# A change to a kernel

A Trainium2 kernel in raw Bass. Each change is traced through the code before it is run; then its result is given, and at the end why.

## The inputs

From the reference program:

~~~python
D_MODEL = 1024
BATCH = 1
SEQ = 256
DEPTH = 1
DEC_BATCH = 8
DEC_SEQ = 8
PAST_LEN = 256
PAGE_SIZE = 128
PLE_DIM = 256
BRANCH_WIDTH = D_MODEL
A_WIDTH = BRANCH_WIDTH
A_GROUPS = 4
A_GROUP_WIDTH = A_WIDTH // A_GROUPS
CHUNK = 128
N_HEADS = 16
HEAD_DIM = BRANCH_WIDTH // N_HEADS
N_KV_HEADS = 4
HEADS_PER_KV = N_HEADS // N_KV_HEADS
CMP_LEN = 32
CMP_STRIDE = 16
CMP_HIDDEN = 256
SEL_LEN = 64
SEL_TOP = 16
SEL_QBLOCK = 64
WINDOW = 512
WIN_QBLOCK = 128
N_BUCKETS = 32
MAX_DISTANCE = 128
N_GROUPS = 4
EXPERTS_PER_GROUP = 8
N_EXPERTS = N_GROUPS * EXPERTS_PER_GROUP
TOP_K = 2
D_EXPERT = 512
MOE_BLOCK = 128
N_KV_SLOTS = 6
N_CACHE_SLOTS = 4
KV_COLS = N_KV_SLOTS * N_KV_HEADS * HEAD_DIM
NSA_GATE_COLS = 3 * N_HEADS
MERGE_GATE_COLS = 2 * D_MODEL
SPLIT_POINTS = (A_WIDTH, 2 * A_WIDTH, 2 * A_WIDTH + BRANCH_WIDTH,
                2 * A_WIDTH + BRANCH_WIDTH + KV_COLS,
                2 * A_WIDTH + BRANCH_WIDTH + KV_COLS + NSA_GATE_COLS)
EPS = 1e-6
NEG = -1e30
~~~

The reference program's inputs, by name, type and shape:

~~~text
x_prompt: float32 [1, 256, 1024]
x_sample: float32 [8, 8, 1024]
cache_kv: float32 [1, 21, 128, 4, 4, 64]
state_win_kv: float32 [1, 8, 256, 2, 4, 64]
page_table: int32 [8, 2]
p_prompt: float32 [1, 1, 256, 256]
p_sample: float32 [1, 8, 8, 256]
rel_bias: float32 [32, 16]
norm_mix: float32 [1, 1024]
w_in: float32 [1, 1024, 6704]
v_norm: float32 [1, 1024]
w_spatial: float32 [1, 4, 128, 128]
b_spatial: float32 [1, 4, 128]
pe_cmp: float32 [1, 2, 32, 64]
w_phi1: float32 [1, 2, 2048, 256]
w_phi2: float32 [1, 2, 256, 64]
w_branch: float32 [1, 2, 1024, 1024]
w_out: float32 [1, 1024, 1024]
norm_ffn: float32 [1, 1024]
w_router_group: float32 [1, 1024, 4]
b_router_group: float32 [1, 4]
w_router_expert: float32 [1, 1024, 32]
b_router_expert: float32 [1, 32]
w_exp_gate: float32 [1, 32, 1024, 512]
w_exp_up: float32 [1, 32, 1024, 512]
w_exp_down: float32 [1, 32, 512, 1024]
norm_ple: float32 [1, 1024]
w_ple_gate: float32 [1, 1024, 1024]
w_ple_proj: float32 [1, 256, 1024]
final_norm: float32 [1024]
~~~

## The kernel

This version passes the check below. Parts that the changes do not touch are left out, as marked.

~~~python
from contextlib import ExitStack
import numpy as np
import concourse.bass as bass
from concourse import mybir
F32 = mybir.dt.float32
I32 = mybir.dt.int32
U32 = mybir.dt.uint32
ALU = mybir.AluOpType
ACT = mybir.ActivationFunctionType
AX = mybir.AxisListType
D = 1024
KT = D // 128
NP, NS, NB = 256, 64, 8
NQ = NS // NB
N = NP + NS
PAST = 256
H, G, HPG, DH = 16, 4, 4, 64
# ... lines 18 to 29 left out
TILES = ((0, 128), (128, 128), (256, 64))
# ... lines 31 to 57 left out
    big = half + (np.log(nf / half) / np.float32(np.log(MAX_DISTANCE / half)) * half).astype(np.int32)
    bucket = np.where(n < half, n, np.minimum(big, BUCKETS - 1))
    hot = np.zeros((BUCKETS + 1, TABN), np.float32)
    hot[bucket, np.arange(TABN)] = dist >= 0
    hot[BUCKETS] = dist < 0
    other = np.where(np.arange(NB)[:, None] == s[None, :] // NQ, 0.0, NEG).astype(np.float32)
    return c, hot, other
def psum_plan():
    jobs = [("cols", 1)]
    jobs += [(("hT", k), 1) for k in range(KT)]
    jobs += [(("kv", 0, 0), 1), ("rs", 1), (("kv", 0, 1), 1), (("kv", 0, 2), 2), ("tab", 1)]
    jobs += [(("kv", c, s), 1 + (s == 2)) for c in (1, 2) for s in range(3)]
    jobs += [("gates", 3), ("ktn", 1)]
    jobs += [(("xt", s, kv), 1) for s in range(NSEQ) for kv in range(2)]
    jobs += [(("h1", kv, hid, half), 1 + (half == 1) + (kv == 1)) for kv in range(2) for hid in range(2) for half in (1, 0)]
    jobs += [(("kc", half), 2) for half in range(2)] + [(("ktp", 0), 1), (("ktp", 1), 1), ("vcs", 1), ("vcp", 1)]
    jobs += [(("q", m), 2) for m in range(KT)]
    jobs += [(("v", 0, 0), 1)] + [(("sc", qt), 2) for qt in range(2)] + [("scs", 1)]
    jobs += [(("pct", 0), 1), (("pct", 1), 1), ("pcts", 1)]
    before, jobs = jobs, []
# ... lines 78 to 83 stand in the diff
            jobs.append((("o", i - 3), 1))
    for b in range(NB + 1):
        if b < NB:
            jobs += [(("ktb", b, 0), 1), (("ktb", b, 1), 1)]
        if b >= 2:
            jobs += [(("ot", b - 2), 2)]
        if b >= 1:
            jobs += [(("pts", b - 1, 0), 2), (("pts", b - 1, 1), 2)]
        if b < NB:
            jobs += [(("ss", b), 1), (("sn", b), 1)]
        if b >= 1:
            jobs += [(("os", b - 1), 1)]
    jobs += [(("ot", NB - 1), 2)]
    attention, jobs = jobs, []
    between = [(("v", c, t), 1 + (t == 2)) for c in range(2) for t in range(3)][1:] + [(("gm", m), 1) for m in range(2 * KT)]
    between += [(("u", m), 1) for m in range(2)]
    jobs += [("ws", 1)] + [(("u", m), 1) for m in (2, 3)] + [("wss", 1)] + [(("u", m), 1) for m in range(4, KT)]
    jobs += [(("mx", m), 2) for m in range(KT)]
    jobs += [(("br", j, m), 1) for j in range(2) for m in range(KT)]
    jobs += [(("ppT", k), 1) for k in range(2)]
    jobs += [(("xo", 0, 0), 1), (("xo", 1, 0), 1), (("xo", 0, 2), 2), (("hT2", 0, 0), 1), (("hT2", 0, 1), 1), (("xo", 1, 2), 2)]
    jobs += [(("router", 0), 1), (("xo", 0, 1), 1), (("hT2", 2, 0), 1), (("hT2", 2, 1), 1), (("router", 2), 1)]
    jobs += [(("xo", 1, 1), 1), (("hT2", 1, 0), 1), (("hT2", 1, 1), 1), (("router", 1), 1)]
    proj = [("rank", 1)] + [(("pp", c, t), 1) for t in range(2) for c in range(2)] + [(("pp", 2), 1)]
    sums = [(("cb", t, c), 1) for t in range(2) for c in range(2)] + [(("cb", 2), 2)]
# ... lines 109 to 120 left out
    assign(jobs, range(8))
# ... lines 122 to 137 left out
def build(nc, x_prompt, x_sample, cache_kv, state_win_kv, page_table, p_prompt, p_sample, rel_bias,
# ... lines 139 to 148 left out
    with ExitStack() as ctx:
# ... lines 150 to 155 left out
        ps = ctx.enter_context(nc.psum_tensor("ps", [128, 8, 512], F32))
# ... lines 157 to 169 left out
        obT = reg_o[:, 0:2560].rearrange("p (m n) -> p m n", m=KT)
# ... lines 171 to 181 left out
        reg_v = sb("reg_v", [128, 12 * DH])
        vcs = reg_v[:, 0:8 * DH].rearrange("p (a d) -> p a d", a=8)
        vcp = reg_v[:, 8 * DH:12 * DH].rearrange("p (a d) -> p a d", a=G)
# ... lines 185 to 189 left out
        obT_flat = obT[:, :, :].rearrange("p m n -> p (m n)")
# ... lines 191 to 215 left out
        kvp = reg_k[:, 1024:3072].rearrange("p (l s n) -> p l s n", l=2, s=2)
# ... lines 217 to 220 left out
        wsT = reg_k[:, 3840:4352].rearrange("p (g n) -> p g n", g=4)
        wssT = reg_k[:, 4352:4608].rearrange("p (g n) -> p g n", g=4)
# ... lines 223 to 240 left out
        p_turned = [early[:, 6144:6656], early[:, 6656:7680]]
        gain_v = reg_kt[:, :]
        pct = reg_pc[:, :].rearrange("p (q g n) -> p q g n", q=2, g=G)
# ... lines 244 to 312 left out
        def filled(eng, job):
            bank, full, _, _ = plan[job]
            eng.wait_ge(bank_full[bank], full)
            return ps[:, bank, :]
        def release(ins, job):
            ins.then_inc(bank_read[plan[job][0]], 1)
        def evacuated(eng, job):
            bank, _, _, read = plan[job]
            eng.wait_ge(bank_read[bank], read)
# ... lines 322 to 337 left out
        def _(sp):
# ... lines 339 to 431 left out
            sp.dma_start(pp_rows[NP:N, :].rearrange("r (c n) -> c r n", c=2), pp_rows_sb[2]).then_inc(pp_out, 16)
# ... lines 433 to 439 left out
            def load_part(part, done, sems):
                sp.wait_ge(done, 1)
                for j in range(2):
                    src = exp_src[j][0, 3].rearrange("(p m) n -> p (m n)", p=128)
                    cols_ = slice(2048 * part, 2048 * part + 2048)
# ... lines 445 to 475 left out
            for t, (t0, rows) in enumerate(TILES):
                sp.dma_start(pp[0:rows, t, :], pp_rows[t0:t0 + rows, :]).then_inc(pp_in, 16)
# ... lines 478 to 488 left out
        def _(pe):
            def begin(job):
                bank, _, read, _ = plan[job]
                if read:
                    pe.wait_ge(bank_read[bank], read)
                return ps[:, bank, :]
            def finish(ins, job):
                ins.then_inc(bank_full[plan[job][0]], 1)
            def x_part(k, t):
                t0, rows = TILES[t]
                out = begin(("hT", k)) if t == 0 else ps[:, plan[("hT", k)][0], :]
                return pe.transpose(out[:, t0:t0 + rows], x[0:rows, t, 128 * k:128 * k + 128], ident[0:rows, 0:rows])
# ... lines 501 to 508 left out
            def turned_tile(t):
                t0, rows = TILES[t]
                for half in range(2):
                    pe.wait_ge(x2_done, 2 * t + half + 1)
                    out = begin(("hT3", t, half))
                    for k in range(4):
                        c0 = 512 * half + 128 * k
                        last = pe.transpose(out[:, rows * k:rows * k + rows], x[0:rows, t, c0:c0 + 128], ident[0:rows, 0:rows])
# ... lines 517 to 523 left out
            def projected_sample():
                out = begin(("pp", 2))
                for k in range(2):
                    for c in range(2):
                        last = pe.matmul(out[64 * c:64 * c + 64, :], pT[:, k, NP:N], w_proj[k][:, 512 * c:512 * c + 512],
# ... lines 529 to 557 left out
            def by_token(job, stationary, w, t, n_k=KT, cols_=slice(0, 512)):
                t0, rows = TILES[t]
                out = begin(job)
                for k in range(n_k):
                    if rows == 64 and n_k == KT:
                        last = two_halves(out, stationary[:, k, t0:t0 + rows], w[:, k, cols_], k)
                    else:
                        last = pe.matmul(out[0:rows, 0:512], stationary[:, k, t0:t0 + rows], w[:, k, cols_],
# ... lines 566 to 589 left out
            for c in range(3):
                w = slots[0][:, 0:4096].rearrange("p (k n) -> p k n", k=8) if c == 0 else chunk_k(("kv", c))
                for s in range(3):
                    out = begin(("kv", c, s))
                    rows = (128, 128, 64)[s]
                    for k in range(KT):
# ... lines 596 to 599 left out
                        if s == 2:
                            last = two_halves(out, hT[:, k, NP:N], w[:, k, :], k)
                        else:
                            last = pe.matmul(out[0:rows, :], hT[:, k, s:NP:2] if c == 0 else hT[:, k, 128 * s:128 * s + 128], w[:, k, :],
                                             start=(k == 0), stop=(k == KT - 1))
                    finish(last, ("kv", c, s))
                    if (c, s) == (0, 0):
# ... lines 607 to 609 left out
                        for t, (t0, n) in enumerate(TILES):
                            pe.matmul(out[:, t0:t0 + n], cst[0:n, K_UP + 127:K_UP + 128].broadcast_to([n, 128]),
# ... lines 612 to 627 left out
            for t, (t0, rows) in enumerate(TILES):
                for k in range(KT):
                    last = pe.matmul(out[0:rows, 48 * t:48 * t + 48], hT[:, k, t0:t0 + rows], wgn[:, k, :],
# ... lines 631 to 677 left out
            for half in range(2):
                out = begin(("kc", half))
                for hid in range(2):
                    last = pe.matmul(out[0:DH, 0:18 * NC], w2[:, 0, hid, :],
# ... lines 682 to 684 left out
            for gp in range(2):
                out = begin(("ktp", gp))
                for s in range(2):
                    for l in range(2):
                        last = pe.transpose(out[:, (2 * s + l) * 128:(2 * s + l) * 128 + 128],
                                            kvp[:, l, s, 128 * gp:128 * gp + 128], ident)
# ... lines 691 to 694 left out
            for job, first, n in (("vcs", 0, 8), ("vcp", 8, 4)):
                out = begin(job)
                for blk in range(n):
                    r = 4 * (first + blk)
                    for hid in range(2):
                        last = pe.matmul(out[:, DH * blk:DH * blk + DH],
# ... lines 701 to 708 left out
            def v_part(n):
                c, t, k = n // 24, n // 8 % 3, n % 8
                t0, rows = TILES[t]
# ... lines 712 to 716 left out
                if t == 2:
                    ins = two_halves(out, hT[:, k, NP:N], w, k)
                else:
                    ins = pe.matmul(out, hT[:, k, t0:t0 + rows], w, start=(k == 0), stop=(k == KT - 1))
# ... lines 721 to 743 left out
            for qt in range(2):
                pe.wait_ge(pc_ready, qt + 1)
                out = begin(("pct", qt))
# ... lines 747 to 749 left out
                finish(last, ("pct", qt))
# ... lines 751 to 761 left out
            def gm_parts(first, count):
                for n in range(first, first + count):
# ... lines 764 to 768 left out
                    c0 = 512 * k + 128 * (m % 4)
                    ins = pe.matmul(ps[:, plan[("gm", m)][0], 0:N], slots[chunk_count(("gm", c))[0]][:, c0:c0 + 128],
# ... lines 771 to 773 left out
            def u_parts(first, count):
                for n in range(first, first + count):
                    m, k = n // 8, n % 8
                    if n == 0:
                        chunk(pe, ("u", 0))
                    if k == 0:
                        begin(("u", m))
                    c0 = 512 * k + 128 * m
                    ins = pe.matmul(ps[:, plan[("u", m)][0], 0:N], slots[chunk_count(("u", 0))[0]][:, c0:c0 + 128],
                                    hT[:, k, :], start=(k == 0), stop=(k == 7))
                    if k == 7:
                        finish(ins, ("u", m))
            evacuated(pe, ("ktp", 0))
            evacuated(pe, ("ktp", 1))
            evacuated(pe, "vcp")
            evacuated(pe, ("pct", 0))
            evacuated(pe, ("pct", 1))
            for i in range(19):
                if i < 16:
                    j, pair, hh, qt, w_ = unit(i)
                    for a in range(2):
# ... lines 795 to 800 stand in the diff
                    v_part(first)
                if 2 <= i <= 17:
                    j, pair, hh, qt, w_ = unit(i - 2)
                    pe.wait_ge(p_ready, i - 1)
                    for n in range(qt + 1):
                        out = begin(("pt", i - 2, n))
                        for part in range(4):
                            c0 = 512 * n + 128 * part
                            last = pe.transpose(out[:, 128 * part:128 * part + 128], p_ring[(i - 2) % 3][:, c0:c0 + 128], ident)
                        finish(last, ("pt", i - 2, n))
                if fill:
                    v_part(first + 1)
                if i >= 3:
                    j, pair, hh, qt, w_ = unit(i - 3)
                    for n in range(qt + 1):
                        evacuated(pe, ("pt", i - 3, n))
                    out = begin(("o", i - 3))
                    n_kt = qt + 1
                    for s in range(2):
# ... lines 820 to 831 stand in the diff
                out = begin(("ot", c))
                finish(pe.transpose(out[0:DH, 0:128], o_rows[c % 2], ident), ("ot", c))
            evacuated(pe, "ktn")
            evacuated(pe, "vcs")
            evacuated(pe, "pcts")
            for b in range(NB + 1):
                if b < NB:
                    pe.wait_ge(keys_in[b % 2], 48 * (b // 2 + 1))
                    for gp in range(2):
                        out = begin(("ktb", b, gp))
                        for s, stage in enumerate((slc_in, win_in)):
                            for l in range(2):
                                last = pe.transpose(out[:, (2 * s + l) * 128:(2 * s + l) * 128 + 128],
                                                    stage[b % 2][:, l, 128 * gp:128 * gp + 128], ident)
                        finish(last, ("ktb", b, gp))
                    gm_parts(16 * b, 4)
                if b >= 2:
                    turn_sample(b - 2)
                if b == NB:
                    u_parts(0, 8)
# ... lines 852 to 877 left out
                if b >= 1:
# ... lines 879 to 887 left out
                    for n, (keys, col, values) in enumerate(parts):
                        for g in range(G):
                            pe.matmul(out[32 * g:32 * g + 32, 0:DH], pts[c % 2][keys, col + 32 * g:col + 32 * g + 32],
                                      values[:, DH * g:DH * g + DH], start=(n == 0), stop=False)
                    for g in range(G):
                        last = pe.matmul(out[32 * g:32 * g + 32, 0:DH], pcts[r:r + 32, c // 4, 32 * g:32 * g + 32],
                                         vcs[r:r + 32, 2 * g + c // 4, :], start=False, stop=True)
                    finish(last, ("os", c))
                if b == NB:
                    u_parts(12, 4)
            turn_sample(NB - 1)
            pe.wait_ge(ws_in_s, 16)
            out = begin("ws")
            for g in range(4):
                last = pe.transpose(out[:, 128 * g:128 * g + 128], ws_in[:, g, :], ident)
            finish(last, "ws")
            for c in range(2):
                w = chunk_k(("u", c))
                for m in range(2 if c == 0 else 0, 4):
                    by_channel(("u", 4 * c + m), w, m, hT)
                if c == 0:
                    evacuated(pe, "ws")
                    out = begin("wss")
                    finish(pe.matmul(out[0:64, 0:256], cst[0:NQ, K_REP:K_REP + 64],
                                     wsT[0:NQ, :, 0:NQ].unsqueeze(2).broadcast_to([NQ, 4, NB, NQ]), start=True, stop=True), "wss")
            evacuated(pe, "wss")
            pe.wait_ge(v_ready, 3)
            for m in range(KT):
# ... lines 916 to 923 stand in the diff
            for j in range(2):
                for c in range(2):
                    w = chunk_k(("br", j, c))
                    for m in range(4):
                        by_channel(("br", j, 4 * c + m), w, m, uT if j == 0 else obT, "mx" if (j, c, m) == (0, 0, 0) else None)
            pe.wait_ge(p_in_s, 32)
            for k in range(2):
                out = begin(("ppT", k))
                for t, (t0, rows) in enumerate(TILES):
                    last = pe.transpose(out[:, t0:t0 + rows], p_in[0:rows, t, 128 * k:128 * k + 128], ident[0:rows, 0:rows])
                finish(last, ("ppT", k))
            def mixed_out(c, t, ks=range(KT)):
                t0, rows = TILES[t]
                w = chunk_k(("xo", c))
                if ks[0] == 0:
                    begin(("xo", c, t))
                out = ps[:, plan[("xo", c, t)][0], :]
                for k in ks:
                    if (c, t) == (0, 0):
                        pe.wait_ge(normed, k + 1)
                    if t == 2:
                        last = two_halves(out, mergedT[:, k, t0:t0 + rows], w[:, k, :], k)
                    else:
                        last = pe.matmul(out, mergedT[:, k, t0:t0 + rows], w[:, k, :], start=(k == 0), stop=(k == KT - 1))
                if ks[-1] == KT - 1:
                    finish(last, ("xo", c, t))
            def turned_half(t, half):
                t0, rows = TILES[t]
                pe.wait_ge(x1_done, 2 * (0, 2, 1)[t] + half + 1)
                out = begin(("hT2", t, half))
                for k in range(4):
                    c0 = 512 * half + 128 * k
                    last = pe.transpose(out[:, rows * k:rows * k + rows], x[0:rows, t, c0:c0 + 128], ident[0:rows, 0:rows])
                finish(last, ("hT2", t, half))
            def routed(t, half):
                t0, rows = TILES[t]
# ... lines 960 to 963 left out
                for k in range(4 * half, 4 * half + 4):
                    last = pe.matmul(out[0:rows, 0:40], hT[:, k, t0:t0 + rows], wr[:, k, :],
# ... lines 966 to 1007 left out
            def gather(bufs, out, s_ready, count, s_done):
# ... lines 1009 to 1013 left out
                for c in range(2):
                    c0 = 512 * c
                    pe.matmul(out[64 * c:64 * c + 64, 0:256], bufs[0:64, 2, :], xn2[0:64, 2, c0:c0 + 256], start=False, stop=True)
                    last = pe.matmul(ps[64 * c:64 * c + 64, 6, 256:512], bufs[64:128, 2, :], xn2[64:128, 2, c0 + 256:c0 + 512],
# ... lines 1018 to 1024 left out
            def turn_sel(i, bank):
                pe.wait_ge(selw_ready, i + 1)
                for t, (t0, rows) in enumerate(TILES):
                    last = pe.transpose(ps[:, bank, t0:t0 + rows], selw[0:rows, t, :], ident[0:rows, 0:rows])
                last.then_inc(sel_turned, 1)
            def gate_up(w_gate, w_up, xb, out, halfway=None):
                ws_ = [w.rearrange("p (k n) -> p k n", k=8) for w in (w_gate, w_up)]
                for k in range(KT):
                    for part in range(2):
                        last = pe.matmul(out[64 * part:64 * part + 64, :], xb[:, k, :], ws_[part][:, k, :],
# ... lines 1035 to 1179 left out
        def _(act):
# ... lines 1181 to 1207 left out
            for k in range(1, KT, 2):
                src = filled(act, ("hT", k))
                release(act.activation(hT[:, k, :], src[:, 0:N], ACT.Copy, scale=cols[:, k:k + 1]), ("hT", k))
# ... lines 1211 to 1214 left out
            release(act.activation(kvc[:, :, :, 1, :], src.rearrange("p (s g d) -> p s g d", s=2, g=G), ACT.Copy, scale=rtok[:, 1:2]), ("kv", 0, 1))
            for c in (1, 2):
                src = filled(act, ("kv", c, 1))
                release(act.activation(kvp[:, 1, c - 1, :], src, ACT.Copy, scale=stat[:, 0, 3, 1:2]), ("kv", c, 1))
            src = filled(act, "gates")
            for t, (t0, n) in enumerate(TILES):
                release(act.activation(gates[0:n, t, :], src[0:n, 48 * t:48 * t + 48], ACT.Sigmoid, scale=stat[0:n, 0, 3, t:t + 1]), "gates")
            for s in range(NSEQ):
                src = filled(act, ("xt", s, 1))
                release(act.activation(xt[:, 1, :, s:s + 3 * NSEQ + 1:NSEQ, :], src.rearrange("p (g c j) -> p j g c", g=G, j=8), ACT.Copy), ("xt", s, 1))
# ... lines 1225 to 1243 left out
            release(act.activation(kT[1].rearrange("p s n -> p (s n)"), src, ACT.Copy), ("ktp", 1))
            act.wait_ge(qs_zero, 1)
            for m in range(KT):
                src = filled(act, ("q", m))
                g, hh = m // 2, 2 * (m % 2) + 1
                base = 64 * (g % 2)
                act.activation(qT[base:base + 64, 4 * (g // 2) + hh, :], src[64:128, 0:N], ACT.Copy, scale=0.125)
                release(act.activation(qs[base:base + 64, :, g, hh * NQ:hh * NQ + NQ],
                                       src[64:128, NP:N].rearrange("p (b t) -> p b t", b=NB), ACT.Copy, scale=0.125), ("q", m))
            def copy_v(n):
# ... lines 1254 to 1256 left out
                if t == 2:
                    for half in range(2):
                        c0 = 512 * c + 256 * half
                        release(act.activation(v[t][0:64, c0:c0 + 256], src[64 * half:64 * half + 64, 0:256], ACT.Copy), ("v", c, t))
                else:
                    release(act.activation(v[t][0:rows, 512 * c:512 * c + 512], src[0:rows, :], ACT.Copy), ("v", c, t))
            for n in range(3):
                act.wait_ge(csub, n + 1)
                if n < 2:
                    c = 7 if n == 0 else NC
                    act.activation(scm[:, :, 0:c], scm[:, :, 0:c], ACT.Exp).then_inc(cexp, 1)
                else:
                    act.activation(scm[:, 0:NB, :], scm[:, 0:NB, :], ACT.Exp).then_inc(cexp, 1)
            copy_v(0)
            copy_v(1)
            def copy_gm(m):
                src = filled(act, ("gm", m))
                release(act.activation(gmT[m // KT][:, m % KT, :], src[:, 0:N], ACT.Copy), ("gm", m))
            for i in range(18):
                if i < 16:
                    w_, o = 128 * (i % 2 + 1), 48 + 16 * (i % 3)
                    for a in range(2):
                        evacuated(act, ("s", i, a))
                        for s in range(2):
                            n = 2 * a + s
                            p_ = p_ring[i % 3][:, w_ * n:w_ * n + w_]
# ... lines 1283 to 1288 stand in the diff
                        if i >= 4:
                            filled(act, ("o", i - 4))
                        release(act.activation(p_turned[i % 2][:, 512 * n:512 * n + 512], src, ACT.Copy), ("pt", i - 2, n))
                if i in (4, 8, 12):
                    copy_v(i // 4 + 1)
            copy_v(5)
            evacuated(act, ("s", 15, 1))
            for b in range(NB + 1):
                if b < NB:
                    src = filled(act, ("ktb", b, 1))
                    if b >= 2:
                        filled(act, ("ss", b - 2))
                    release(act.activation(ktb[b % 2][:, 1].rearrange("p s l t -> p (s l t)"), src, ACT.Copy), ("ktb", b, 1))
                if b >= 1:
                    src = filled(act, ("pts", b - 1, 0))
                    if b >= 3:
                        filled(act, ("os", b - 3))
                    else:
                        filled(act, ("o", 15))
                    release(act.activation(pts[(b - 1) % 2][:, 0:256], src[:, 0:256], ACT.Copy), ("pts", b - 1, 0))
                    release(act.activation(pts[(b - 1) % 2][0:64, 256:384], src[0:64, 256:384], ACT.Copy), ("pts", b - 1, 0))
# ... lines 1310 to 1339 left out
            def copy_turned(t, half):
                t0, rows = TILES[t]
                src = filled(act, ("hT2", t, half))
                release(act.activation(hT[:, 4 * half:4 * half + 4, t0:t0 + rows],
                                       src[:, 0:4 * rows].rearrange("p (k n) -> p k n", k=4), ACT.Copy), ("hT2", t, half))
# ... lines 1345 to 1347 left out
            for k in range(2):
                src = filled(act, ("ppT", k))
                release(act.activation(pT[:, k, :], src[:, 0:N], ACT.Copy), ("ppT", k))
# ... lines 1351 to 1353 left out
            for c in range(2):
                src = filled(act, ("xo", c, 2))
                release(act.activation(xo_half[:, c, :], src[64:128, 0:256], ACT.Copy), ("xo", c, 2))
# ... lines 1357 to 1363 left out
            act.activation(xn2[:, 1, :].rearrange("p (m q) -> p m q", m=KT), x[:, 1, :].rearrange("p (q m) -> p m q", m=KT),
                           ACT.Copy, scale=stat[:, 2, 3, 1:2]).then_inc(xn_act, 1)
            def copy_projected(c, t):
                src = filled(act, ("pp", c, t))
                release(act.activation(pp_rows_sb[t][:, 512 * c:512 * c + 512], src, ACT.Copy), ("pp", c, t))
# ... lines 1369 to 1377 left out
            def activated(i, par, last_one=False):
# ... lines 1379 to 1381 left out
                if not last_one:
                    act.wait_ge(gathered, e + 2)
                    act.activation(xg, ps[:, 1 - par, :], ACT.Copy).then_inc(xg_ready, 1)
            def result(i, par, first=False):
# ... lines 1386 to 1388 left out
                act.activation(ye[par], ps[:, 4 + par, :], ACT.Copy).then_inc(ye_ready, 1)
            def rows_back_to_x(t):
                rms = stat[:, 2, 2, t:t + 1]
                if t == 0:
                    act.wait_ge(rms_ready, 4)
                    act.wait_ge(down_done, 2)
                    link(act.activation(stat[64:128, 2, 2, 2:3], stat[0:64, 2, 2, 2:3], ACT.Copy))
                if t < 2:
                    c, m = (2, 4) if t == 0 else (1, 8)
                    act.activation(x[:, t, :].rearrange("p (q c m) -> p c m q", c=c, m=m), xn2[:, t, :].rearrange("p (c m q) -> p c m q", c=c, m=m),
                                   ACT.Copy, scale=rms).then_inc(x1_back, 1)
                    return
                for r in range(2):
                    half = slice(64 * r, 64 * r + 64)
                    act.activation(x[0:64, 2, :].rearrange("p (q c m) -> p c m q", c=2, m=4)[:, :, 2 * r:2 * r + 2, :],
                                   xn2[half, 2, :].rearrange("p (c m q) -> p c m q", c=2, m=4)[:, :, 2 * r:2 * r + 2, :],
                                   ACT.Copy, scale=rms[half]).then_inc(x1_back, 1)
            act.sem_inc(ye_ready, 2)
            act.wait_ge(gathered, 1)
            act.activation(xg, ps[:, 0, :], ACT.Copy).then_inc(xg_ready, 1)
            copy_projected(1, 1)
            src = filled(act, ("pp", 2))
            release(act.activation(pp_rows_sb[2], src, ACT.Copy), ("pp", 2))
# ... lines 1412 to 1432 left out
            act.activation(ye[1], ps[:, 5, :], ACT.Copy).then_inc(ye_ready, 1)
            act.wait_ge(ranked, 1)
            most = act.value_load(route[:, :].bitcast(I32)[0:1, 1019:1020], min_val=0, max_val=N)
            with act.If(most > SLOTS):
                act.wait_ge(combined, 2)
                act.sem_inc(ov["ye"], 1)
                with act.Fori(0, NE) as e:
                    for blk in range(EXTRA):
                        n = e * EXTRA + blk + 1
                        act.wait_ge(ov["gathered"], n)
                        act.activation(xg, ps[:, 4, :], ACT.Copy).then_inc(ov["xg"], 1)
# ... lines 1444 to 1447 left out
                        act.activation(ye[0], ps[:, 5, :], ACT.Copy).then_inc(ov["ye"], 1)
# ... lines 1449 to 1456 left out
            def copy_x2(t):
                t0, rows = TILES[t]
                src = filled(act, ("hT3", t, 1))
                for k in range(4):
                    ins = act.activation(hT[:, 4 + k, t0:t0 + rows], src[:, rows * k:rows * k + rows], ACT.Copy, scale=cols[:, 20 + k:21 + k])
# ... lines 1462 to 1464 left out
            release(act.activation(cb_half, src[64:128, :], ACT.Copy), ("cb", 2))
# ... lines 1466 to 1474 left out
            for t in range(3):
                rows = TILES[t][1]
                rs = stat[0:rows, 3, 3, t:t + 1]
                for c in range(2):
                    src = filled(act, ("pg", c, t))
                    if t == 2:
                        for half in range(2):
                            c0 = 512 * c + 256 * half
                            release(act.activation(pgate[0:64, t, c0:c0 + 256], src[64 * half:64 * half + 64, 0:256], ACT.Sigmoid,
# ... lines 1484 to 1492 left out
        def _(dve):
# ... lines 1494 to 1498 left out
            def rstd(n, squared=None, count=None, ts=slice(0, 3)):
                dve.wait_ge(sq_done, squared or 3 * (n + 1))
                dve.tensor_scalar(stat[:, n, 1, ts], stat[:, n, 0, ts], 1.0 / D, EPS, ALU.mult, ALU.add).then_inc(var_ready, 1)
# ... lines 1502 to 1523 left out
            for c in range(3):
# ... lines 1525 to 1527 left out
                else:
                    release(dve.tensor_scalar(kvp[:, 0, c - 1, :], src, stat[:, 0, 3, 0:1], None, ALU.mult), ("kv", c, 0))
                src = filled(dve, ("kv", c, 2))
                for half in range(2):
                    c0, part = 512 * c + 256 * half, slice(64 * half, 64 * half + 64)
                    release(dve.tensor_scalar(kvs[0:64, c0:c0 + 256], src[part, 0:256], rtok[part, 2:3], None, ALU.mult), ("kv", c, 2))
# ... lines 1534 to 1569 left out
            src = filled(dve, "vcp")
            release(dve.tensor_copy(vcp[:, :, :].rearrange("p a d -> p (a d)"), src[:, 0:256]), "vcp")
            dve.memset(qs.rearrange("p b g n -> p (b g n)"), 0.0).then_inc(qs_zero, 1)
            dve.wait_ge(qs_zero, 1)
            for m in range(KT):
                src = filled(dve, ("q", m))
                g, hh = m // 2, 2 * (m % 2)
                base = 64 * (g % 2)
                dve.tensor_scalar(qT[base:base + 64, 4 * (g // 2) + hh, :], src[0:64, 0:N], 0.125, None, ALU.mult)
                release(dve.tensor_scalar(qs[base:base + 64, :, g, hh * NQ:hh * NQ + NQ],
                                          src[0:64, NP:N].rearrange("p (b t) -> p b t", b=NB), 0.125, None, ALU.mult), ("q", m))
# ... lines 1581 to 1584 left out
            for qt in range(2):
# ... lines 1586 to 1589 left out
                for par in range(2):
                    out = scm.rearrange("p (g r h) c -> p g r h c", g=2, r=2)[:, :, par, :, 0:n]
                    bias = tz.rearrange("p (g r h) e -> p g r h e", g=2, r=2)[:, :, par, :, e0:e0 + 16 * n - 15:16]
                    release(dve.tensor_tensor(out, src[:, par, :, :, 0:n], bias, ALU.add), job)
# ... lines 1594 to 1598 left out
                link(dve.tensor_reduce(small[:, 32:48], sc_, AX.X, ALU.add))
# ... lines 1600 to 1609 left out
            release(dve.tensor_tensor(sc_, src, bias, ALU.add), "scs")
# ... lines 1611 to 1614 left out
            link(dve.tensor_reduce(small[:, 32:40], sc_, AX.X, ALU.add))
# ... lines 1616 to 1623 left out
            dve.tensor_tensor(bn, bn, bs[:, PAST:PAST + NQ].unsqueeze(1).broadcast_to([128, NB * NB, NQ]), ALU.add).then_inc(bsn_ready, 1)
            dve.wait_ge(bsn_ready, 1)
            for qt in range(2):
                src = filled(dve, ("pct", qt))
                release(dve.tensor_copy(pct[:, qt].rearrange("p g n -> p (g n)"), src), ("pct", qt))
# ... lines 1629 to 1641 left out
            for i in range(20):
                if i < 16:
                    j, qt = i // 2, i % 2
                    w_, o = 128 * (qt + 1), 48 + 16 * (i % 3)
                    if i >= 3:
                        filled(dve, ("pt", i - 3, (i - 3) % 2))
                    for a in range(2):
                        src = filled(dve, ("s", i, a))
                        h = 8 * (j // 4) + 4 * a + j % 4
                        for s in range(2):
                            n = 2 * a + s
                            last = dve.tensor_tensor_reduce(out=p_ring[i % 3][:, w_ * n:w_ * n + w_], in0=src[:, w_ * s:w_ * s + w_],
                                                            in1=tz[:, h, 128 - 128 * qt:128 - 128 * qt + w_], scale=-1.0, scalar=3e38,
                                                            op0=ALU.add, op1=ALU.min, accum_out=small[:, o + n:o + n + 1])
                        release(last, ("s", i, a))
                if 1 <= i <= 16:
                    j, qt = (i - 1) // 2, (i - 1) % 2
                    w_, o, h = 128 * (qt + 1), 48 + 16 * ((i - 1) % 3), 8 * (j // 4) + j % 4
                    dve.wait_ge(exp_done, i)
                    link(dve.reciprocal(small[:, o + 8:o + 12], small[:, o + 4:o + 8]))
                    gate = gates[:, qt, 16:48].rearrange("p (s h) -> p h s", s=2)[:, h:h + 5:4, :]
                    factor = small[:, o + 8:o + 12]
                    link(dve.tensor_tensor(factor.rearrange("p (a s) -> p a s", a=2), factor.rearrange("p (a s) -> p a s", a=2), gate, ALU.mult))
                    rows = p_ring[(i - 1) % 3][:, 0:4 * w_].rearrange("p (n w) -> p n w", n=4)
                    dve.tensor_tensor(rows, rows, factor.unsqueeze(2).broadcast_to([128, 4, w_]), ALU.mult).then_inc(p_ready, 1)
# ... lines 1667 to 1673 stand in the diff
                    release(dve.tensor_copy(obT[64 * par:64 * par + 64, :, NP + NQ * c:NP + NQ * c + NQ].rearrange("p (a h) t -> p a h t", a=2),
                                            src[:, :, par]), ("ot", c))
            for b in range(NB + 1):
                if b < NB:
                    src = filled(dve, ("ktb", b, 0))
                    if b >= 2:
                        filled(dve, ("ss", b - 2))
                    release(dve.tensor_copy(ktb[b % 2][:, 0].rearrange("p s l t -> p (s l t)"), src), ("ktb", b, 0))
                if b >= 2:
                    place_sample(b - 2)
                if b >= 1:
                    c = b - 1
                    src = filled(dve, ("pts", c, 1))
                    filled(dve, ("os", b - 3) if b >= 3 else ("o", 15))
                    release(dve.tensor_copy(pts[c % 2][:, 384:640], src[:, 0:256]), ("pts", c, 1))
                    release(dve.tensor_copy(pts[c % 2][0:64, 640:768], src[0:64, 256:384]), ("pts", c, 1))
                if b < NB:
                    src = filled(dve, ("ss", b))
                    buf = s_ring[b % 2].rearrange("p (s n) -> p s n", s=2)
                    bias = bs[:, 0:PAST].rearrange("p (t l) -> p l t", l=2).unsqueeze(1).broadcast_to([128, 2, 2, 128])
                    release(dve.tensor_tensor(buf[:, :, 0:256].rearrange("p s (l t) -> p s l t", l=2),
                                              src.rearrange("p (s l t) -> p s l t", s=2, l=2), bias, ALU.add), ("ss", b))
                    src = filled(dve, ("sn", b))
                    release(dve.tensor_tensor(buf[:, :, 256:320], src[:, 0:128].rearrange("p (s t) -> p s t", s=2),
                                              bsn[:, b, :].unsqueeze(1).broadcast_to([128, 2, 64]), ALU.add), ("sn", b))
                    evacuated(dve, ("ss", b))
                    evacuated(dve, ("sn", b))
                    maxima(b % 2, b, buf)
                    weighted(16 + b, b % 2, buf, gsamp[:, b, 1:3], 320)
                if b >= 1:
                    c = b - 1
                    src = filled(dve, ("os", c))
                    release(dve.tensor_copy(o_rows[c % 2], src[:, 0:DH]), ("os", c))
            place_sample(NB - 1)
            filled(dve, ("os", NB - 1))
            dve.memset(reg_pc[:, 768:1024], 0.0).then_inc(blank, 1)
            src = filled(dve, "ws")
# ... lines 1711 to 1716 stand in the diff
            dve.tensor_copy(bmix[:, :, 128:256], bmix[:, :, 0:128]).then_inc(bmix_ready, 1)
            dve.tensor_copy(bmix[:, :, 256:320].rearrange("p g (b t) -> p g b t", b=NB),
                            bmix[:, :, 0:NQ].unsqueeze(2).broadcast_to([128, 4, NB, NQ])).then_inc(bmix_ready, 1)
            rstd(1)
            dve.wait_ge(gain_v_in, 16)
            for t, (_, rows) in enumerate(TILES):
                dve.scalar_tensor_tensor(out=v[t][0:rows, :], in0=v[t][0:rows, :], scalar=stat[0:rows, 1, 3, t:t + 1],
                                         in1=gain_v[0:rows, :], op0=ALU.mult, op1=ALU.mult).then_inc(v_ready, 1)
            dve.wait_ge(bmix_ready, 2)
            for m in range(KT):
                src = filled(dve, ("mx", m))
                job = ("mx", m)
                ins = dve.tensor_tensor(mix_tmp, src[:, 0:N], bmix[:, m // 2, :], ALU.add)
                release(ins, job)
                bank, _, read, _ = plan[job]
                dve.wait_ge(bank_read[bank], read + 1)
                evacuated(dve, ("u", m))
                release(dve.tensor_tensor(uT[:, m, :], uT[:, m, :], mix_tmp, ALU.mult), job)
                evacuated(dve, job)
            for m in range(KT):
                src = filled(dve, ("br", 0, m))
                dve.wait_ge(gm_ready, 1)
                release(dve.tensor_tensor(mergedT[:, m, :], src[:, 0:N], gmT[0][:, m, :], ALU.mult), ("br", 0, m))
            for m in range(KT):
# ... lines 1741 to 1745 left out
                dve.tensor_tensor(mergedT[:, m, :], mergedT[:, m, :], gmT[1][:, m, :], ALU.add).then_inc(normed, 1)
# ... lines 1747 to 1751 left out
            def add_half(t, c):
                src = filled(dve, ("xo", c, t))
                if t < 2:
                    xs = x[:, t, 512 * c:512 * c + 512]
                    release(dve.tensor_tensor(xs, xs, src, ALU.add), ("xo", c, t))
# ... lines 1757 to 1760 left out
                release(dve.tensor_tensor(xs, xs, src[0:64, 0:256], ALU.add), ("xo", c, 2))
                evacuated(dve, ("xo", c, 2))
                xs = x[0:64, 2, 512 * c + 256:512 * c + 512]
                dve.tensor_tensor(xs, xs, xo_half[:, c, :], ALU.add).then_inc(x1_done, 1)
            def copy_turned(t, half):
                t0, rows = TILES[t]
                src = filled(dve, ("hT2", t, half))
                release(dve.tensor_copy(hT[:, 4 * half:4 * half + 4, t0:t0 + rows],
# ... lines 1769 to 1785 left out
            def choose(tiles, ts):
                n = len(tiles)
                for t in tiles:
                    rows = TILES[t][1]
                    src = filled(dve, ("router", t))
                    release(dve.scalar_tensor_tensor(out=logits[0:rows, t, :], in0=src[0:rows, 0:40],
                                                     scalar=stat[0:rows, 2, 3, t:t + 1], in1=biasr[0:rows, :],
                                                     op0=ALU.mult, op1=ALU.add), ("router", t))
# ... lines 1794 to 1807 left out
                link(dve.tensor_reduce(se8[:, ts, :], prod[:, ts, :].rearrange("p t (g j) -> p t j g", g=4), AX.X, ALU.add))
# ... lines 1809 to 1813 left out
                link(dve.scalar_tensor_tensor(out=e12[:, :, ts], in0=gf[:, ts].unsqueeze(1).broadcast_to([128, 2, n]),
                                              scalar=float(EPG), in1=i12[:, :, ts], op0=ALU.mult, op1=ALU.add))
# ... lines 1816 to 1821 left out
                return dve.tensor_tensor(aa[:, ts, :], a12[:, 0, ts, :], a12[:, 1, ts, :], ALU.add)
# ... lines 1823 to 1838 left out
            dve.tensor_tensor(route[:, 920:952], aa[:, 0, :], aa[:, 2, :], ALU.add).then_inc(assigned, 1)
# ... lines 1840 to 1855 left out
            def add_rows():
                return dve.tensor_tensor(xg[:, 256:512], xg[:, 256:512], ps[:, 6, 256:512], ALU.add)
# ... lines 1858 to 1868 left out
            for k, a_ in enumerate((a1, a2)):
                link(dve.tensor_tensor(tmp, a_, ranks, ALU.mult))
                link(dve.tensor_reduce(rank12[:, 3 * k:3 * k + 3], tmp, AX.X, ALU.add))
            dve.wait_ge(choice_exps, 1)
            link(dve.tensor_reduce(den, lg4, AX.X, ALU.add))
            link(dve.reciprocal(pg, den))
            dve.wait_ge(choice_exps, 2)
            link(dve.tensor_scalar(den, dl, 1.0, None, ALU.add))
# ... lines 1877 to 1879 left out
            for k, (e_, a_) in enumerate(((e1, a1), (e2, a2))):
# ... lines 1881 to 1886 left out
                link(dve.tensor_scalar(i1, rk, -float(SLOTS + 1), 0.0, ALU.add, ALU.max))
                link(dve.scalar_tensor_tensor(out=dest_more[:, 3 * k:3 * k + 3], in0=e_, scalar=float(MORE), in1=i1, op0=ALU.mult, op1=ALU.add))
# ... lines 1889 to 1896 left out
            def slot_rows():
                dve.wait_ge(slots_summed, 1)
                dve.tensor_scalar(slot_row[:, :].bitcast(U32), ps[:, 5, 0:NE], cst[:, K_HALF:K_HALF + 1], None, ALU.add).then_inc(ranked, 1)
            def weigh_slots(n):
# ... lines 1901 to 1903 left out
                link(dve.tensor_tensor(we, we, we1, ALU.add))
# ... lines 1905 to 1943 left out
            def main_rows(t):
# ... lines 1945 to 1947 left out
                for k in range(2):
                    dve.scalar_tensor_tensor(out=x[0:rows, t, :], in0=gath[k][t][0:rows, :], scalar=w_main[0:rows, 3 * k + t:3 * k + t + 1],
                                             in1=x[0:rows, t, :], op0=ALU.mult, op1=ALU.add).then_inc(x_main, 1)
                    dve.wait_ge(x_main, 2 * t + k + 1)
            def add_sums(t):
                for c in range(2):
                    xs = x[:, t, 512 * c:512 * c + 512]
                    src = filled(dve, ("cb", t, c))
                    release(dve.tensor_tensor(xs, xs, src, ALU.add), ("cb", t, c))
                    evacuated(dve, ("cb", t, c))
                    dve.sem_inc(x2_done, 1)
            def add_sample_sums():
                xs = x[0:64, 2, 0:512]
                src = filled(dve, ("cb", 2))
                release(dve.tensor_tensor(xs, xs, src[0:64, :], ALU.add), ("cb", 2))
# ... lines 1963 to 1966 left out
                dve.tensor_tensor(xs, xs, cb_half, ALU.add).then_inc(x2_done, 1)
            def copy_x2(t):
                t0, rows = TILES[t]
                src = filled(dve, ("hT3", t, 0))
                release(dve.tensor_tensor(hT[:, 0:4, t0:t0 + rows], src[:, 0:4 * rows].rearrange("p (k n) -> p k n", k=4),
# ... lines 1972 to 1981 left out
            with dve.Else():
# ... lines 1983 to 2000 left out
                for t, (_, rows) in enumerate(TILES):
                    for k in range(2):
                        dve.scalar_tensor_tensor(out=x[0:rows, t, :], in0=gath[k][t][0:rows, :],
                                                 scalar=w_more[0:rows, 3 * k + t:3 * k + t + 1],
                                                 in1=x[0:rows, t, :], op0=ALU.mult, op1=ALU.add).then_inc(ov["added"], 1)
# ... lines 2006 to 2016 left out
            for t, (_, rows) in enumerate(TILES):
                for c in range(2):
                    part = pgate[0:rows, t, 512 * c:512 * c + 512]
                    xs = x[0:rows, t, 512 * c:512 * c + 512]
                    evacuated(dve, ("pg", c, t))
                    link(dve.tensor_tensor(part, part, pp[0:rows, t, 512 * c:512 * c + 512], ALU.mult))
                    dve.tensor_tensor(xs, xs, part, ALU.add).then_inc(y_done, 1)
                dve.wait_ge(sq_done, 13 + t)
                dve.tensor_scalar(stat[:, 4, 1, t:t + 1], stat[:, 4, 0, t:t + 1], 1.0 / D, EPS, ALU.mult, ALU.add).then_inc(var_ready, 1)
# ... lines 2026 to 2030 left out
        def _(pool):
# ... lines 2032 to 2045 left out
            for l in range(2):
                pool.dma_start(rows[:, l, 0:512].rearrange("t (a d) -> t a d", d=DH),
                               kvc[:, :, :, l, :].rearrange("p s g d -> p (s g) d")).then_inc(kv_out, 16)
            pool.dma_start(kv_rows_prompt.rearrange("a b (l t) s g d -> (a b t) l (s g d)", l=2)[:, :, 512:1024], kvp[:, :, 0, :]).then_inc(kv_out, 16)
            pool.dma_start(win_prompt.rearrange("a b (l t) s g d -> (a b t) l (s g d)", l=2), kvp[:, :, 1, :]).then_inc(kv_out, 16)
# ... lines 2051 to 2063 left out
            filled(pool, "vcp")
            for b in range(NB):
# ... lines 2066 to 2071 left out
                for part, sems in ((0, keys_in), (1, values_in)):
                    if b >= 2:
                        filled(pool, ("ktb", b - 2, 1) if part == 0 else ("os", b - 2))
                    cols_ = slice(256 * part, 256 * part + 256)
                    for half in range(2):
                        pool.dma_start(slc_in[b % 2][64 * half:64 * half + 64, :, cols_].rearrange("p l (a d) -> p l a d", d=DH),
                                       page_rows(b, half)[:, :, 8 + 4 * part:12 + 4 * part, :]).then_inc(sems[b % 2], 16)
# ... lines 2079 to 2114 left out
            for t, (t0, rows) in enumerate(TILES):
                if t == 1:
                    pool.wait_ge(combined, 1)
                for k in range(2):
                    pool.dma_start(gath[k][t][0:rows, :], y_rows[N * k + t0:N * k + t0 + rows, :]).then_inc(rows_back[t], 16)
# ... lines 2120 to 2151 left out
_OUTS = [('y_prompt', (1, NP, D)), ('y_sample', (NB, NQ, D)), ('kv_rows_prompt', (1, 1, NP, 4, G, DH)),
         ('kv_rows_sample', (1, NB, NQ, 4, G, DH)), ('win_prompt', (1, 1, NP, 2, G, DH)),
         ('win_sample', (1, NB, PAST, 2, G, DH)), ('chunk_v_sample', (1, NB, NQ, D))]
# ... lines 2155 to 2169 left out
~~~

## The check

Each version is built for the chip and then run in the instruction-level simulator with its race detector on. The run must end, and the outputs must be finite and agree with the reference within bounds. A version can fail by a data race, a semaphore race, a deadlock, NaN or inf, wrong values, a read of memory that it has not written, or a refusal by the build. The simulator fills memory that was never written with NaN and refuses most reads of bytes that still belong to an earlier tile. The race detector takes semaphore waits and drains, with what follows from them, as order. Queue order serves between TensorE's matmuls and transposes, except in the row-tile case below; on another engine it does not order a compute instruction's write after an earlier compute instruction's read, whatever the distance. It also counts as data races, when nothing orders them, two engines on one PSUM bank and 32-partition quadrant, reads included; two matmuls from different row tiles of one tiling mode into one bank and quadrant; and two Pool instructions in which different Q7 cores both read or both write the same 16 partitions, the cores being counted from each operand's start partition. A wait on an engine's compute instruction covers its earlier compute instructions. Most reads of SBUF or PSUM bytes last written under another tensor's name are refused, padding included.

## Change 1, to the kernel above

~~~diff
--- before.py
+++ after.py
@@ -78,6 +78,8 @@
     for i in range(19):
         if i < 16:
             jobs += [(("s", i, a), 1) for a in range(2)]
+        if i < 2:
+            jobs += [(("oc", 2 * i + n), 1) for n in range(2)]
         if 2 <= i <= 17:
             jobs += [(("pt", i - 2, n), 1) for n in range(1 + i % 2)]
         if i >= 3:
@@ -795,6 +797,15 @@
                         out, half = begin(("s", i, a)), slice(64 * a, 64 * a + 64)
                         finish(pe.matmul(out[:, 0:2 * w_], qT[half, j, 128 * qt:128 * qt + 128], kT[pair][half, :, 0:w_],
                                          start=True, stop=True), ("s", i, a))
+                if i < 2:
+                    for n in (2 * i, 2 * i + 1):
+                        out = begin(("oc", n))
+                        for part in range(2):
+                            for a in range(2):
+                                g = 2 * part + a
+                                last = pe.matmul(out[64 * a:64 * a + 64, 256 * part:256 * part + 256], vcp[32 * n:32 * n + 32, g, :],
+                                                 pct[32 * n:32 * n + 32, :, g, :], start=True, stop=True)
+                        finish(last, ("oc", n))
                 fill = 2 if i < 14 or i in (16, 17) else 0
                 first = 16 + 2 * i if i < 14 else 44 + 2 * (i - 16)
                 if fill:
@@ -820,12 +831,8 @@
                         for kt in range(n_kt):
                             for a in range(2):
                                 g, c0 = 2 * pair + a, 128 * ((2 * a + s) * n_kt + kt)
-                                pe.matmul(out[64 * a:64 * a + 64, 0:128], kvp[:, kt, s, 256 + DH * g:256 + DH * g + DH],
-                                          p_turned[qt][:, c0:c0 + 128], start=(s == 0 and kt == 0), stop=False)
-                    for a in range(2):
-                        g = 2 * pair + a
-                        last = pe.matmul(out[64 * a:64 * a + 64, 0:128], vcp[32 * hh:32 * hh + 32, g, :],
-                                         pct[32 * hh:32 * hh + 32, qt, g, :], start=False, stop=True)
+                                last = pe.matmul(out[64 * a:64 * a + 64, 0:128], kvp[:, kt, s, 256 + DH * g:256 + DH * g + DH],
+                                                 p_turned[qt][:, c0:c0 + 128], start=(s == 0 and kt == 0), stop=(s == 1 and kt == n_kt - 1))
                     finish(last, ("o", i - 3))
             def turn_sample(c):
                 evacuated(pe, ("os", c))
@@ -916,8 +923,8 @@
                 out = begin(("mx", m))
                 g = m // 2
                 for t, (t0, rows) in enumerate(TILES):
-                    rhs = wsT[:, g, :] if t < 2 else wssT[0:64, g, :]
-                    last = pe.matmul(out[:, t0:t0 + rows], v[t][0:rows, 128 * m:128 * m + 128], rhs, start=True, stop=True)
+                    rhs = wsT[:, g, :] if t < 2 else wssT[:, g, :]
+                    last = pe.matmul(out[:, t0:t0 + rows], v[t][:, 128 * m:128 * m + 128], rhs, start=True, stop=True)
                 finish(last, ("mx", m))
             for b in range(NB):
                 evacuated(pe, ("ot", b))
@@ -1283,6 +1290,10 @@
                             last = act.activation(p_, p_, ACT.Exp, scale=-1.0, bias=small[:, o + n:o + n + 1],
                                                   accum_out=small[:, o + 4 + n:o + 5 + n])
                     last.then_inc(exp_done, 1)
+                if i < 2:
+                    for n in (2 * i, 2 * i + 1):
+                        src = filled(act, ("oc", n))
+                        release(act.activation(obT[:, n:n + 5:4, 0:NP], src.rearrange("p (j q) -> p j q", j=2), ACT.Copy), ("oc", n))
                 if i >= 2:
                     for n in range(i % 2 + 1):
                         src = filled(act, ("pt", i - 2, n))
@@ -1667,7 +1678,9 @@
                 if i >= 4:
                     j, qt = (i - 4) // 2, (i - 4) % 2
                     src = filled(dve, ("o", i - 4))
-                    release(dve.tensor_copy(obT[:, j, 128 * qt:128 * qt + 128], src[:, 0:128]), ("o", i - 4))
+                    evacuated(dve, ("oc", j % 4))
+                    out = obT[:, j, 128 * qt:128 * qt + 128]
+                    release(dve.tensor_tensor(out, src[:, 0:128], out, ALU.add), ("o", i - 4))
             def place_sample(c):
                 src = filled(dve, ("ot", c))[0:64, 0:128].rearrange("p (a r h t) -> p a r h t", a=2, r=2, h=4)
                 for par in range(2):
@@ -1711,6 +1724,8 @@
             release(dve.tensor_tensor(wsT, src.rearrange("p (g n) -> p g n", g=4),
                                       upper.unsqueeze(1).broadcast_to([128, 4, 128]), ALU.mult), "ws")
             src = filled(dve, "wss")
+            dve.memset(wssT[64:128], 0.0)
+            dve.memset(v[2][64:128, :], 0.0)
             release(dve.tensor_tensor(wssT[0:64], src[0:64, 0:256].rearrange("p (g n) -> p g n", g=4),
                                       cst[0:64, K_BLK:K_BLK + 64].unsqueeze(1).broadcast_to([64, 4, 64]), ALU.mult), "wss")
             dve.wait_ge(bmix_in, 16)
~~~

### Trace

1. Hunks in order.
- `psum_plan`: four new jobs `("oc", 0..3)`, one reader each, after the `s` jobs of i = 0, 1.
- PE: for i < 2, four matmuls per `oc` job from `vcp[32n:32n+32]` and `pct[32n:32n+32, :, g, :]` into a full bank.
- PE: the `vcp`/`pct` tail of each `o` group is removed; `stop` moves to the last `kvp` matmul.
- PE `mx`: tile 2 contracts over 128 partitions of `v[2]` and `wssT` instead of 64.
- ACT: copies each `oc` bank into `obT[:, n:n+5:4, 0:NP]`.
- DVE: the `o` evacuation becomes an add onto `obT`, after `evacuated(dve, ("oc", j % 4))`.
- DVE: two memsets, `wssT[64:128]` and `v[2][64:128, :]`.

2. Job order. The plan lists s(i,0), s(i,1), oc(2i), oc(2i+1), and PE issues them in that order. ACT at i = 0 waits `evacuated(act, ("s", 0, a))`, runs Exp, then `filled(act, ("oc", 0))` and `("oc", 1)`. PE needs nothing from ACT's trip 0 before oc 0 and 1, beyond a bank's earlier reader. DVE first waits on an oc job at its i = 4, and ACT releases oc 3 in its trip 1. ACT's trip 1 needs DVE trip 1's release of s(1,a) and PE's oc 2 and oc 3. No cycle appears in the printed lines. `assign` (lines 109 to 121) is mostly left out; each oc job has count 1 and exactly one `release`.

3. oc inputs. `vcp` and `pct` are written by DVE and released under "vcp" and ("pct", qt). PE holds `evacuated(pe, "vcp")` and both `pct` waits before the loop, so the earlier reads are covered. The removed tail carried no wait of its own. Later overwrite: `dve.memset(reg_pc[:, 768:1024], 0.0)` follows `filled(dve, ("os", NB - 1))`, a PE instruction later than the oc matmuls.

4. oc PSUM layout. Moving operand: 2 × 128 = 256 columns; output 64 partitions × 256 columns. For n = 0: part 0 writes columns 0:256 on both halves, part 1 columns 256:512. Every matmul has `start=True, stop=True`. The Trainium skill ("PSUM — Partial Sum Buffer") states that the first-matmul flag clears bits, not data, so part 0's values survive part 1. All four matmuls of a job share row tile 32n. Do jobs 0 and 1, from row tiles 0 and 32, meet in one bank? They are separate jobs. If the plan reuses a bank, `begin` waits for the earlier job's read, which follows that job's finish. That closes the row-tile hazard.

5. oc index mapping. Job n, part p lands in `obT` block n + 4p, with g = 2p + a on partitions 64a. DVE's score loop uses h = 8(j//4) + 4a + j%4, so g = h//4 = 2(j//4) + a and the head within the group is j%4. With j = n + 4p: pair = p, hh = n. `unit` is not printed, but this agrees with the `qT` index `4 * (g // 2) + hh`. Columns (qt, 128) give tokens 0:256. The slice n:n+5:4 yields 0,4 for n = 0 and 3,7 for n = 3 (stop 8, in bounds).

6. The o group. i−3 = 0 (n_kt 1): s=0 starts, s=1 stops. i−3 = 15 (n_kt 2): start at (0,0), stop at (1,1), for each a on its own quadrants. The flags are consistent.

7. DVE add. At i = 4: j = 0, waits oc 0. At i = 12: j = 4, waits oc 0 again, which wrote block 4. At i = 19: j = 7, waits oc 3. The ACT write carries the release, so the read-after-write is ordered. One PSUM input and one SBUF input make a legal operand pair. Each (j, qt) region is updated once.

8. Does the ACT write into `obT` come too early for an alias? `obT` is a view of `reg_o`, and `obT_flat` and lines 157 to 199 are partly left out; other users of those bytes cannot be listed. The write now follows oc 0 rather than o 0. By then ACT has waited on DVE's s(0,1) release and on PE's oc job, which cover all earlier DVE and PE instructions. No conflict is printed.

9. Memset of `wssT[64:128]`: who last touched `reg_k[64:128, 4352:4608]`? Only `wsT` (3840:4352) and `kvp` (1024:3072) are printed as neighbours, and both are disjoint. DVE has just waited on "wss", a late PE instruction. The reader is PE `mx`, after `evacuated(pe, "wss")`. That release sits on the DVE instruction after both memsets, and a wait on a compute instruction covers the engine's earlier compute instructions. Both zero fills are therefore ordered before the matmul.

10. Memset of `v[2][64:128, :]`: who else touches those bytes?
- Printed writers of `v[2]`: ACT `copy_v` writes `v[t][0:64, ...]` only. DVE's `scalar_tensor_tensor` writes `v[t][0:rows]` with rows 64. Both are disjoint from partitions 64:128.
- Does an unordered reader exist on partitions 0:64? Not relevant, since the memset does not touch them.
- The definition of `v` is left out. If `v[2]` had only 64 partitions, the slice would be refused; the printed `v[t][0:64, ...]` slicing fits a taller tensor but does not prove it.
- Earlier users under an alias: DVE's waits at this point cover PE up to "wss". They also cover ACT indirectly, through `evacuated(pe, ("pt", ...))` and the bank waits of the sample loop. ACT sums of squares for `rstd(1)` are waited only afterwards (`dve.wait_ge(sq_done, ...)`). Those lines are left out, so whether they read `v[2]` on all 128 partitions cannot be seen. The other per-tile operations use `0:rows`.
- The `chunk_v_sample` store is also left out. It has 64 rows, matching partitions 0:64.

11. Neighbours on DVE. Before the memsets comes the `wsT` write; after them, the `wssT[0:64]` write reading PSUM and `cst`. No byte is shared among the four instructions. A memset starting at partition 64 with 64 partitions is quadrant-aligned.

12. mx values. m = 0: tiles 0 and 1 had rows 128, so `v[t][:, ...]` is the same operand as before. Tile 2: stationary `v[2][0:128, 0:128]`, moving `wssT[0:128, 0, :]` with 64 columns, output columns 256:320. The upper 64 rows contribute 0 × 0, with no NaN since both sides are filled. m = 7 reads columns 896:1024, inside the memset's full width. All three matmuls now contract over 128 partitions and write one bank. `pe.wait_ge(v_ready, 3)` covers the scaled lower half.

13. Numerics. The compressed part is added in fp32 on DVE rather than in PSUM; only the summation order differs.

14. Weighing. No fault follows from the printed lines. The riskiest printed new access is DVE's read-modify-write of `obT` after ACT's copy, closed by `evacuated(dve, ("oc", j % 4))`. Next is PE's read of the zero-filled halves, closed by `evacuated(pe, "wss")`. Remaining risk lies in unprinted aliases of `reg_o`, `reg_k` and `v[2]`, which would show as a data race. The forecast is a pass.

Verdict before the run: it passes the check (chance of passing: 66 in 100).

### Result

The version passed the check. It also gave the right result on a Trainium2 chip.

## Why change 1 passed

A near version failed with a data race:

~~~text
PsumBankConflict: PSUM bank conflict (core 0): PE WRITE(ps) and the earlier PE WRITE(ps) both use PSUM bank 2, partitions 0-31, and nothing orders them: the earlier instruction is PE instruction #600 and engine PE is only synchronized with PE instructions through #592. PSUM collision: two Tensor Engine matmuls from different row tiles (stationary operands at SBUF partitions 0 and 32, tiling mode 32x64) write the same PSUM bank quadrant (partitions 0-63 and 0-63) without ordering. The PE array runs different row tiles of one tiling mode concurrently; on trn2 this is NRT error 1004 (PSUM_COLLISION) at 4 or more fp32 columns per matmul and silently wrong sums at 1-2 columns.
[cut]
~~~

From that version to this one:

~~~diff
--- before.py
+++ after.py
@@ -802,10 +802,8 @@
                         out = begin(("oc", n))
                         for part in range(2):
-                            j = 2 * n + part
-                            hh = j % 4
                             for a in range(2):
-                                g = 2 * (j // 4) + a
-                                last = pe.matmul(out[64 * a:64 * a + 64, 256 * part:256 * part + 256], vcp[32 * hh:32 * hh + 32, g, :],
-                                                 pct[32 * hh:32 * hh + 32, :, g, :], start=True, stop=True)
+                                g = 2 * part + a
+                                last = pe.matmul(out[64 * a:64 * a + 64, 256 * part:256 * part + 256], vcp[32 * n:32 * n + 32, g, :],
+                                                 pct[32 * n:32 * n + 32, :, g, :], start=True, stop=True)
                         finish(last, ("oc", n))
                 fill = 2 if i < 14 or i in (16, 17) else 0
@@ -1296,5 +1294,5 @@
                     for n in (2 * i, 2 * i + 1):
                         src = filled(act, ("oc", n))
-                        release(act.activation(obT[:, 2 * n:2 * n + 2, 0:NP], src.rearrange("p (j q) -> p j q", j=2), ACT.Copy), ("oc", n))
+                        release(act.activation(obT[:, n:n + 5:4, 0:NP], src.rearrange("p (j q) -> p j q", j=2), ACT.Copy), ("oc", n))
                 if i >= 2:
                     for n in range(i % 2 + 1):
@@ -1681,5 +1679,5 @@
                     j, qt = (i - 4) // 2, (i - 4) % 2
                     src = filled(dve, ("o", i - 4))
-                    evacuated(dve, ("oc", j // 2))
+                    evacuated(dve, ("oc", j % 4))
                     out = obT[:, j, 128 * qt:128 * qt + 128]
                     release(dve.tensor_tensor(out, src[:, 0:128], out, ALU.add), ("o", i - 4))
~~~

The weakest place is the new `oc` job: four TensorE matmuls into one PSUM bank, with no wait among them. The Trainium skill ("PSUM — Partial Sum Buffer") states that different column tiles may write one bank together, but different row tiles may not, and software must order them. The message gives the same rule: different row tiles of one tiling mode run concurrently.

The near version set `j = 2 * n + part` and `hh = j % 4`. Job 0 then took `vcp[32 * hh:32 * hh + 32, g, :]` from partition 0 for part 0 and from partition 32 for part 1. For a = 0 both wrote partitions 0-63 of one bank, 256 columns each. That matches the message's "partitions 0 and 32, tiling mode 32x64" and "0-63 and 0-63". The message names `ps` and bank 2 but no job: job 2 (j = 4 and 5) made the same pair of row tiles, and jobs 1 and 3 mixed the row tiles at 64 and 96, so every job had the fault.

The passing version slices `vcp[32 * n:32 * n + 32, g, :]`, so one job has one row tile, and `g = 2 * part + a` varies only the free index. Different row tiles belong to different jobs. A reused bank is entered through `begin`, which waits for the earlier read. The job now holds blocks n and n + 4, hence `obT[:, n:n + 5:4, 0:NP]` and `evacuated(dve, ("oc", j % 4))`.

The trace in hindsight. Step 4 decided it: "All four matmuls of a job share row tile 32n", the property the near version lacked. Steps 5 and 7 recount correctly: blocks 0,4 and 3,7; oc 0, 0, 3 at i = 4, 12, 19.

Steps 2 and 4 rested on the left-out `assign`. Step 5 inferred `unit`. Steps 8, 9 and 10 rested on unprinted aliases and the unprinted shape of `v`. The pass settles these for the check: `v[2][64:128, :]` builds, no alias of `reg_o`, `reg_k` or `v[2]` raced, and the head mapping gives right values.

To carry over. When several matmuls with 32-row stationary operands are packed into one PSUM bank, write down each one's stationary start partition and output quadrants. Two different row tiles of one tiling mode on one bank and quadrant need separate banks or quadrants, or a wait or an explicit drain between them, even at disjoint columns.
